# A change to a kernel

A Trainium2 kernel in Tile for eight cores. Each change is traced through the code before it is run; then its result is given, and at the end why.

## The inputs

From the reference program:

~~~python
D_MODEL = 1024
BATCH = 1
SEQ = 128
DEPTH = 2
DEC_BATCH = 1
DEC_SEQ = 512
PAST_LEN = 128
GRID_W = 64
N_MIXERS = 2
N_ATTN_LAYERS = (DEPTH + N_MIXERS - 1) // N_MIXERS
N_POOL_LAYERS = DEPTH // N_MIXERS
N_HEADS = 8
N_KV_HEADS = 2
HEAD_DIM = 128
GROUP = N_HEADS // N_KV_HEADS
QKV_DIM = (N_HEADS + 2 * N_KV_HEADS) * HEAD_DIM
ROPE_AXIS_DIM = HEAD_DIM // 2
ROPE_THETA = 10000.0
Q_BLOCK = 128
POOL_WINDOWS = (2, 4, 8, 16)
N_POOL_GROUPS = 4
POOL_GROUP_DIM = D_MODEL // N_POOL_GROUPS
PEER_HEADS = 8
PEER_N_KEYS = 128
PEER_N_EXPERTS = PEER_N_KEYS * PEER_N_KEYS
PEER_TOPK = 16
PEER_QUERY_DIM = 256
PEER_HALF = PEER_QUERY_DIM // 2
PEER_BLOCK = 128
EPS = 1e-6
kernel_name = "hybrid_dit_gqa_pool_peer_step"
_drawn_inputs = setup_float32
def setup_float32(seed: int = 0) -> dict:
    key = jax.random.key(0)
    ks = jax.random.split(key, 24)
    f32 = jnp.float32
    nrm = lambda k, shp: jax.random.normal(k, shp, f32)
    return {
        "x_prompt": nrm(ks[0], (BATCH, SEQ, D_MODEL)),
        "x_sample": nrm(ks[1], (DEC_BATCH, DEC_SEQ, D_MODEL)),
        "cache_k": nrm(ks[2], (DEC_BATCH, N_ATTN_LAYERS, PAST_LEN, N_KV_HEADS, HEAD_DIM)),
        "cache_v": nrm(ks[3], (DEC_BATCH, N_ATTN_LAYERS, PAST_LEN, N_KV_HEADS, HEAD_DIM)),
        "c": nrm(ks[4], (DEC_BATCH, D_MODEL)),
        "c_ctx": nrm(ks[5], (D_MODEL,)),
        "ada_w": nrm(ks[6], (DEPTH, D_MODEL, 6 * D_MODEL)) * (0.5 * D_MODEL ** -0.5),
        "ada_b": nrm(ks[7], (DEPTH, 6 * D_MODEL)) * 0.02,
        "norm_mix_g": 1.0 + 0.1 * nrm(ks[8], (DEPTH, D_MODEL)),
        "norm_ffn_g": 1.0 + 0.1 * nrm(ks[9], (DEPTH, D_MODEL)),
        "final_norm_g": 1.0 + 0.1 * nrm(ks[10], (D_MODEL,)),
        "attn_w_qkv": nrm(ks[11], (N_ATTN_LAYERS, D_MODEL, QKV_DIM)) * D_MODEL ** -0.5,
        "attn_q_norm_g": 1.0 + 0.1 * nrm(ks[12], (N_ATTN_LAYERS, HEAD_DIM)),
        "attn_k_norm_g": 1.0 + 0.1 * nrm(ks[13], (N_ATTN_LAYERS, HEAD_DIM)),
        "attn_w_o": nrm(ks[14], (N_ATTN_LAYERS, N_HEADS * HEAD_DIM, D_MODEL)) * (N_HEADS * HEAD_DIM) ** -0.5,
        "pool_w": nrm(ks[15], (N_POOL_LAYERS, N_POOL_GROUPS, POOL_GROUP_DIM, POOL_GROUP_DIM)) * POOL_GROUP_DIM ** -0.5,
        "pool_scale": 1.0 + 0.1 * nrm(ks[16], (N_POOL_LAYERS, D_MODEL)),
        "peer_wq": nrm(ks[17], (DEPTH, D_MODEL, PEER_HEADS * PEER_QUERY_DIM)) * D_MODEL ** -0.5,
        "peer_keys": nrm(ks[18], (DEPTH, PEER_HEADS, 2, PEER_N_KEYS, PEER_HALF)) * PEER_HALF ** -0.5,
        "peer_u": nrm(ks[19], (DEPTH, PEER_N_EXPERTS, D_MODEL)) * D_MODEL ** -0.5,
        "peer_v": nrm(ks[20], (DEPTH, PEER_N_EXPERTS, D_MODEL)),
    }
def setup_float32(seed=0):
    import zlib
    import numpy as np
    out = dict(_drawn_inputs(seed))
    spreads = {}
    factors = {'attn_q_norm_g': 2.679}
    for name, (base, spread) in spreads.items():
        noise = np.random.default_rng([zlib.crc32(name.encode()), seed]).standard_normal(out[name].shape)
        drawn = base * np.exp(spread * noise) if base else spread * noise
        out[name] = __import__('jax').numpy.asarray(drawn.astype(out[name].dtype))
    for name, factor in factors.items():
        out[name] = (out[name] * factor).astype(out[name].dtype)
    return out
def setup_inputs():
    return {k: jnp.asarray(v).astype(jnp.bfloat16) for k, v in setup_float32(0).items()}
~~~

## The kernel

This version passes the check below. Parts that the changes do not touch are left out, as marked.

~~~python
import numpy as np
import concourse.bass as bass
from concourse import mybir
from concourse.masks import make_identity
F32 = mybir.dt.float32
BF16 = mybir.dt.bfloat16
I32 = mybir.dt.int32
ACT = mybir.ActivationFunctionType
ALU = mybir.AluOpType
AX = mybir.AxisListType
GROUPS = [list(range(8))]
P = 128
D = 1024
DC = 8
NT = 640
TOK = 80
HT = TOK // 2
NPR = 16
EPS = 1e-6
RECTS = ((0, 1, 16), (1, 1, 8), (2, 2, 5), (4, 4, 3), (8, 8, 1))
NCAND = sum(na * nb for _, na, nb in RECTS)
# ... lines 22 to 38 left out
def rope_tables():
    n, half = 512, 32
    rows = n // 64
    row = np.repeat(np.arange(rows), 64).astype(np.float32)
# ... lines 43 to 49 left out
def pool_tables():
    out = np.zeros((8, 128, 3, 4, TOK), np.float32)
    for r in range(8):
        mine = own_tokens(r)
        index = {t: i for i, t in enumerate(mine)}
        edge = {}
        for o in range(8):
            if o == r:
                continue
            theirs = own_tokens(o)
            for i in range(16):
                edge[theirs[i]] = (1, o * 16 + i)
                edge[theirs[16 + i]] = (2, o * 16 + i)
        for c, (s, t) in enumerate(mine):
            n = 128 if s == 0 else 512
            for w, win in enumerate(WINDOWS):
                lo, hi = max(t - win // 2, 0), min(t + win // 2, n)
                for u in range(lo, hi):
                    if (s, u) in index:
                        out[r, index[(s, u)], 0, w, c] += 1.0 / (hi - lo)
                    else:
                        k, p = edge[(s, u)]
                        out[r, p, k, w, c] += 1.0 / (hi - lo)
                out[r, c, 0, w, c] -= 1.0
    return out
def kernel(tc, ins, outs):
    nc = tc.nc
    pid = nc.partition_id()
    kvh = pid // 4
    from contextlib import ExitStack
    with ExitStack() as es:
        cst = es.enter_context(tc.sbuf_pool(name="cst", bufs=1))
        wts = es.enter_context(tc.sbuf_pool(name="wts", bufs=1))
# ... lines 83 to 85 left out
        def bankpair():
            return psA.tile([P, 2, 512], F32, tag="A", name="pA")
# ... lines 88 to 90 left out
        def evac(out, in_):
            evac_turn[0] ^= 1
            if evac_turn[0]:
                nc.scalar.copy(out, in_)
            else:
                nc.vector.tensor_copy(out, in_)
        ident = cst.tile([P, P], BF16, name="ident")
        make_identity(nc, ident[:])
# ... lines 99 to 107 stand in the diff
        nc.vector.tensor_copy(iota_a[:], iota_i[:, 0:16].unsqueeze(2).to_broadcast([P, 16, 16]))
        iota_t = cst.tile([P, P, 8], BF16, name="iota_t")
        nc.vector.tensor_copy(iota_t[:], iota_i[:].unsqueeze(2).to_broadcast([P, P, 8]))
        code = cst.tile([P, NCAND], I32, name="code")
        at = 0
        for a0, na, nb in RECTS:
            nc.gpsimd.iota(
                code[:, at : at + na * nb].rearrange("p (a b) -> p a b", b=nb),
                pattern=[[16, na], [1, nb]], base=a0 * 16, channel_multiplier=0,
            )
            at += na * nb
# ... lines 119 to 212 stand in the diff
        nc.vector.tensor_copy(vec[:], pt[:, 0:P])
        sil = cst.tile([P, 2, DC], F32, name="sil")
        nc.scalar.activation(sil[:].rearrange("p a c -> p (a c)"), vec[:, 0:16], ACT.Silu)
        s4 = cst.tile([P, DC, 4], BF16, name="s4")
        silT = sil[:].rearrange("p a c -> p c a")
        nc.vector.tensor_copy(s4[:, :, 0:2], silT)
        nc.vector.tensor_tensor(s4[:, :, 2:4], silT, s4[:, :, 0:2], ALU.subtract)
        m_all = []
        def modulation_own(layer, aw):
            pm = bank()
            pmv = pm[:, 0:24].rearrange("p (b c) -> p b c", c=4)
            for b in range(6):
                for c in range(DC):
                    nc.tensor.matmul(pmv[:, b, :], aw[:, c, b * P : b * P + P], s4[:, c, :], start=c == 0, stop=c == DC - 1)
            ml = cst.tile([P, 6, 2], F32, name=f"ml{layer}")
            mb = cst.tile([P, 6, 2], F32, name=f"mb{layer}")
            nc.vector.tensor_tensor(
                mb[:], pmv[:, :, 0:2],
                vec[:, voff["ab"] + 6 * layer : voff["ab"] + 6 * layer + 6].unsqueeze(2).to_broadcast([P, 6, 2]), ALU.add)
            nc.vector.tensor_tensor(ml[:], pmv[:, :, 2:4], mb[:], ALU.add)
            return ml
        def modulation_gather(layer, ml):
            ma = cst.tile([P, 8, 12], F32, name=f"ma{layer}")
            with tc.collective(replica_groups=GROUPS, shared_outs=[ma[:]], sems=1) as cc:
                cc.remote_dma_broadcast_einops(ma[:], ml[:].rearrange("p b c -> p (b c)"), remote_sem=cc.sems[0], repeat="R p f -> S p R f")
                cc.wait_inc(cc.sems[0], 16, acquire=[ma[:]])
            m_all.append(ma[:].rearrange("p r (b c) -> p (r b) c", c=2))
        def mod(layer, k):
            return m_all[layer][:, k * DC : k * DC + DC, :]
        def expand(dst, src):
            nc.gpsimd.tensor_copy(dst[:, :, 0:NPR], src[:, :, 1:2].to_broadcast([P, DC, NPR]))
            nc.gpsimd.tensor_copy(dst[:, :, NPR:TOK], src[:, :, 0:1].to_broadcast([P, DC, TOK - NPR]))
        def scaled(layer, k, gkey, name):
            t = res.tile([P, DC, 2], F32, name=name)
            g = vec[:, voff[gkey] + DC * layer : voff[gkey] + DC * layer + DC].unsqueeze(2).to_broadcast([P, DC, 2])
            nc.gpsimd.tensor_scalar(t[:], mod(layer, k), 1.0, None, ALU.add)
            nc.gpsimd.tensor_tensor(t[:], t[:], g, ALU.mult)
            return t
        modulation_gather(0, modulation_own(0, adaw0))
# ... lines 252 to 262 stand in the diff
        for c in range(DC):
            pb = bank(BF16)
# ... lines 265 to 277 stand in the diff
        SC = float(P) ** -0.5
        nc.vector.tensor_scalar(gq[:, 0, :], gqb[:, 0, :], SC, None, ALU.mult)
        nc.vector.tensor_copy(gq[:, 1, :], gqb[:, 1, :])
        ssq = att.tile([P, 5, 2], F32, name="ssq")
        sk1 = att.tile([P, 1], F32, name="sk1")
        qraw = att.tile([P, 5, 2, P], F32, name="qraw")
        vall = att.tile([P, 5, P], BF16, name="vall")
        nk = att.tile([P, 2, P], BF16, name="nk")
        nv = att.tile([P, 2, P], BF16, name="nv")
        k1raw = att.tile([P, P], F32, name="k1raw")
        for i in range(5):
            pa = bankpair()
            for c in range(DC):
                nc.tensor.matmul(pa[:, 0, 0:384], hT[:, c, i * P : i * P + P], wq_sb[:, c, 0:384], start=c == 0, stop=c == DC - 1)
# ... lines 292 to 308 stand in the diff
                dst = qb[:, 0, j, :] if i == 0 else qraw[:, i, j, :]
                nc.vector.scalar_tensor_tensor(dst, qraw[:, i, j, :], ssq[:, i, j : j + 1], gq[:, j, :], ALU.mult, ALU.mult)
        nc.vector.scalar_tensor_tensor(nk[:, 1, :], k1raw[:], sk1[:], gq[:, 1, :], ALU.mult, ALU.mult)
        nc.gpsimd.tensor_copy(nk[:, 0, :], qb[:, 0, 1, :])
        nc.gpsimd.tensor_copy(nv[:, 0, :], vall[:, 0, :])
        nc.sync.dma_start(outs[2].rearrange("a b t h d -> (a b t) h d"), nk[:])
        nc.sync.dma_start(outs[3].rearrange("a b t h d -> (a b t) h d"), nv[:])
        t1 = att.tile([P, 4, 2, P], F32, name="t1")
        t2 = att.tile([P, 4, 2, P], F32, name="t2")
        for j in range(2):
            nc.gpsimd.tensor_tensor(t1[:, :, j, :], qraw[:, 1:5, j, :], rope[:, 0, :, :], ALU.mult)
            for s in range(2):
                src = qraw[:, 1:5, j, :].rearrange("p i (b s f) -> p i b s f", b=2, s=2)[:, :, :, 1 - s, :]
                dst = t2[:, :, j, :].rearrange("p i (b s f) -> p i b s f", b=2, s=2)[:, :, :, s, :]
# ... lines 323 to 328 left out
        pb = bank(BF16)
# ... lines 330 to 332 left out
        pb = bank(BF16)
# ... lines 334 to 345 left out
        for i in range(5):
            pa = bankpair()
            pr = att.tile([P, NT], BF16, name="pr", bufs=2)
# ... lines 349 to 369 left out
        pa = bankpair()
        nc.tensor.matmul(pa[:, 1, 0:P], vall[:, 0, :], pTp[:], start=True, stop=True)
        for c in range(5):
            nc.tensor.matmul(pa[:, 0, :], cv[:] if c == 0 else vall[:, c, :], pTs[:, c, :, :], start=c == 0, stop=c == 4)
        nc.vector.tensor_copy(oS[:, :, 0:16], pa[:, 1, 0:P].rearrange("p (s t) -> p s t", s=8))
        po = pa[:, 0, :].rearrange("p (s t) -> p s t", s=8)
        nc.scalar.copy(oS[:, :, 16:24], po[:, :, 0:8])
        nc.scalar.copy(oS[:, :, 24:32], po[:, :, 56:64])
        nc.vector.tensor_copy(oS[:, :, 32:80], po[:, :, 8:56])
        oR = att.tile([P, 8, TOK], BF16, name="oR")
# ... lines 380 to 389 stand in the diff
        for h in range(2):
            pm = bank()
            pmv = pm[:, 0 : 4 * TOK].rearrange("p (c t) -> p c t", t=TOK)
            for c in range(4):
                for r in range(8):
                    nc.tensor.matmul(pmv[:, c, :], w_o[:, r, (4 * h + c) * P : (4 * h + c) * P + P], oR[:, r, :], start=r == 0, stop=r == 7)
            sl = slice(4 * h, 4 * h + 4)
            nc.vector.tensor_tensor(xcur[:, sl, :], pmv, g1[:, sl, :], ALU.mult)
            nc.vector.tensor_tensor(xcur[:, sl, :], xcur[:, sl, :], x0[:, sl, :], ALU.add)
# ... lines 399 to 421 stand in the diff
            expand(t, src)
            return t
        def peer(layer, x):
# ... lines 425 to 445 stand in the diff
                nc.tensor.transpose(pb[:, p * P : p * P + P], keys_l[layer][:, p, :], ident[:])
            nc.scalar.copy(keysT[:].rearrange("p a n -> p (a n)"), pb[:, 0 : 2 * P])
            scr = pe.tile([P, 2, 2, 2, NT], BF16, name="scr", tag="gr0")
            qs = scr[:, 0]
            sp = scr[:, 1].rearrange("p a b t -> p (a b t)").bitcast(I32).rearrange("p (q i n) -> p q i n", q=2, i=5)
            scr2 = pe.tile([P, 2, 10, 16, 16], BF16, name="scr2", tag="gr1")
            iabx, eq = scr2[:, 0], scr2[:, 1]
            pq = [bankpair(), bankpair()]
# ... lines 454 to 465 left out
            for p in range(2):
                pa = bankpair()
# ... lines 468 to 471 left out
                for i0, n in ((0, 4), (4, 1)):
                    src = pa[:, i0 // 4, 0 : n * P].bitcast(I32).rearrange("p (i n) -> p i n", i=n)
                    nc.vector.scalar_tensor_tensor(
                        sp[:, p, i0 : i0 + n, :], src, -128,
                        iota_i[:].unsqueeze(1).to_broadcast([P, n, P]), ALU.bitwise_and, ALU.bitwise_or)
            acts = [pe.tile([P, 16, 8, HT], BF16, name="act", tag=f"act{h2}") for h2 in range(2)]
            def u_chunk(e):
                pa = bankpair()
                for c in range(DC):
                    for h2 in range(2):
                        nc.tensor.matmul(
# ... lines 483 to 501 stand in the diff
            at = 0
            for a0, na, nb in RECTS:
                o = c54[:, :, at : at + na * nb].rearrange("p i (a b) -> p i a b", b=nb)
                nc.vector.tensor_tensor(
                    o, v16[:, 0, :, a0 : a0 + na].unsqueeze(3).to_broadcast([P, 5, na, nb]),
                    v16[:, 1, :, 0:nb].unsqueeze(2).to_broadcast([P, 5, na, nb]), ALU.add)
                at += na * nb
# ... lines 509 to 524 stand in the diff
            nc.vector.tensor_scalar(ab[:, 0], wi, 4, 15, ALU.logical_shift_right, ALU.bitwise_and)
            nc.vector.tensor_scalar(ab[:, 1], wi, 15, None, ALU.bitwise_and)
            abb = sm.tile([P, 10, 16], BF16, name="abb", tag="abb")
            nc.vector.tensor_copy(abb[:], ab[:].rearrange("p q i k -> p (q i) k"))
            nc.vector.tensor_tensor(
                eq, abb[:].unsqueeze(2).to_broadcast([P, 10, 16, 16]),
                iota_a[:].unsqueeze(1).to_broadcast([P, 10, 16, 16]), ALU.is_equal)
            nc.vector.tensor_tensor(eq, eq, iabx, ALU.mult)
# ... lines 533 to 539 left out
            pb = bank(BF16)
# ... lines 541 to 545 left out
            with tc.collective(replica_groups=GROUPS, shared_outs=[ixg[:]], sems=1) as cc:
                inc = cc.remote_dma_broadcast_einops(
                    ixg[:], cT[:], remote_sem=cc.sems[0], rearrange="R (q k) (S t) -> S (R k) q t", sizes={"q": 3, "k": 16, "S": 8, "t": TOK})
                cc.wait_inc(cc.sems[0], inc, acquire=[ixg[:]])
            gr, gsds = [], []
            def g_batch(h2, t0):
                if t0 == 0:
                    gsds.append(pe.tile([P, P, HT], BF16, name="gsd", tag=f"gsd{h2}"))
                oh = sm.tile([P, 2, P, 8], BF16, name="oh", tag="oh", bufs=2)
                tt = h2 * HT + t0
                sel = lambda q: ixg[:, q, tt : tt + 8].unsqueeze(1).to_broadcast([P, P, 8])
                nc.vector.tensor_tensor(oh[:, 0], iota_t[:], sel(0), ALU.is_equal)
                nc.vector.tensor_tensor(oh[:, 1], iota_t[:], sel(1), ALU.is_equal)
                nc.vector.tensor_tensor(oh[:, 0], oh[:, 0], sel(2), ALU.mult)
                for b in range(2):
# ... lines 561 to 567 stand in the diff
                    inc = cc.remote_dma_broadcast_einops(
                        g[:].rearrange("p r i t -> p r (i t)"), gsds[h2][:].rearrange("p (s i) t -> p s (i t)", s=8),
                        remote_sem=cc.sems[0], rearrange="R p S f -> S p R f")
                    cc.wait_inc(cc.sems[0], inc, acquire=[g[:]])
                gr.append(g)
# ... lines 573 to 630 stand in the diff
                nc.tensor.matmul(pa[0:TOK, j // 2, (j % 2) * 256 : (j % 2) * 256 + 256], hb[:, 2 * j + k, :], pw[:, j, k, :], start=k == 0, stop=k == 1)
# ... lines 632 to 644 stand in the diff
            pmv = pm[:, 0 : 4 * TOK].rearrange("p (c t) -> p c t", t=TOK)
            for c4 in range(4):
                c = 4 * hf_ + c4
                w = c // 2
                nc.tensor.matmul(pmv[:, c4, :], y[:, c * P : c * P + P], mp[0:TOK, 0, w, :], start=True, stop=False)
                nc.tensor.matmul(pmv[:, c4, :], yp[:, c * P : c * P + P], mp[:, 1, w, :], start=False, stop=False)
                nc.tensor.matmul(pmv[:, c4, :], ys[:, c * P : c * P + P], mp[:, 2, w, :], start=False, stop=True)
# ... lines 652 to 659 stand in the diff
        yb = sm.tile([P, DC, TOK], BF16, name="yb", tag="sq")
        nc.vector.tensor_tensor(yb[:], yf[:], vec[:, voff["fg"] : voff["fg"] + DC].unsqueeze(2).to_broadcast([P, DC, TOK]), ALU.mult)
        pb = bank(BF16)
        for c in range(DC):
            nc.tensor.transpose(pb[0:TOK, c * P : c * P + P], yb[:, c, :], ident[:])
        yt = sm.tile([TOK, D], BF16, name="yt", tag="se")
        nc.vector.tensor_copy(yt[:], pb[0:TOK, :])
        ya = pe.tile([TOK, 8, D], BF16, name="ya", tag="act")
        with tc.collective(replica_groups=GROUPS, shared_outs=[ya[:]], sems=1) as cc:
            inc = cc.remote_dma_broadcast_einops(ya[:], yt[:], remote_sem=cc.sems[0], repeat="R t d -> S t R d")
            cc.wait_inc(cc.sems[0], inc, acquire=[ya[:]])
# ... lines 671 to 676 left out
~~~

## The check

Each version is built for the chip and then run in the instruction-level simulator with its race detector on. The run must end, and the outputs must be finite and agree with the reference within bounds. A version can fail by a data race, a semaphore race, a deadlock, NaN or inf, wrong values, a read of memory that it has not written, or a refusal by the build. The simulator fills memory that was never written with NaN and refuses most reads of bytes that still belong to an earlier tile. Tile gives a tile its slot at its first write; tiles of one tag take their slots in the order in which the code first writes them, while other ready work may be reordered; a deadlock over slots is found when the kernel is built.

## Change 1, to the kernel above

~~~diff
--- before.py
+++ after.py
@@ -99,9 +99,20 @@
         identf = cst.tile([P, P], F32, name="identf")
         make_identity(nc, identf[:])
         ones = cst.tile([P, P], BF16, name="ones")
-        nc.vector.memset(ones[:], 1.0)
+        nc.vector.memset(ones[:], 1.0 / D)
         eps_t = cst.tile([P, 1], F32, name="eps_t")
         nc.vector.memset(eps_t[:], EPS)
+        warm = cst.tile([P, 1], F32, name="warm")
+        def rsqrt_eps(out, in_):
+            nc.scalar.activation(out, in_, ACT.Sqrt, bias=eps_t[:])
+            nc.vector.reciprocal(out, out)
+        def load_table(func):
+            nc.scalar.activation(warm[:], eps_t[:], func)
+        def after(dma, inst):
+            tc.add_manual_dep(
+                dma.ins, inst.ins.name, mybir.DependencyInfo(mybir.DependencyClass.Sync, mybir.DependencyReason.DATA),
+                reason="bulk load behind the exchange")
+            return dma
         iota_i = cst.tile([P, P], I32, name="iota_i")
         nc.gpsimd.iota(iota_i[:], pattern=[[1, P]], base=0, channel_multiplier=0)
         iota_a = cst.tile([P, 16, 16], BF16, name="iota_a")
@@ -119,94 +130,92 @@
         rows = cst.tile([P, P], BF16, name="rows")
         nc.vector.memset(rows[:], 0.0)
         r8 = lambda ap: ap.flatten().rearrange("(r f) -> r f", f=P)
-        at = 0
         voff = {}
-        for key, ap in (
-            ("c", ins["c"][:, :]), ("ctx", ins["c_ctx"][:]), ("ab", ins["ada_b"][:, :]),
-            ("nm", ins["norm_mix_g"][:, :]), ("nf", ins["norm_ffn_g"][:, :]),
-            ("fg", ins["final_norm_g"][:]), ("ps", ins["pool_scale"][:, :]),
-        ):
+        nrow = [0]
+        def row(eng, key, ap):
             v = r8(ap)
             n = v.shape[0]
-            nc.sync.dma_start(rows[at : at + n, :], v)
-            voff[key] = at
-            at += n
-        nrow = at
+            eng.dma_start(rows[nrow[0] : nrow[0] + n, :], v)
+            voff[key] = nrow[0]
+            nrow[0] += n
         ap_ = es.enter_context(ExitStack())
         att = ap_.enter_context(tc.sbuf_pool(name="attn", bufs=1))
-        def load_ada(layer):
-            t = att.tile([P, DC, 768], BF16, name=f"adaw{layer}")
-            for h in range(2):
-                nc.sync.dma_start(
-                    t[:, 4 * h : 4 * h + 4, :],
-                    ins["ada_w"][layer, 512 * h : 512 * h + 512, :].rearrange("(c p) n -> p c n", p=P),
-                )
-            return t
-        adaw0 = load_ada(0)
+        def ada_tile(layer):
+            return att.tile([P, DC, 768], BF16, name=f"adaw{layer}", tag="adaw")
+        def load_ada(layer, t, h):
+            return nc.sync.dma_start(
+                t[:, 4 * h : 4 * h + 4, :],
+                ins["ada_w"][layer, 512 * h : 512 * h + 512, :].rearrange("(c p) n -> p c n", p=P))
         xt = att.tile([P, 5, D], BF16, name="xt")
+        adaw0 = ada_tile(0)
+        row(nc.sync, "c", ins["c"][:, :])
+        row(nc.scalar, "ctx", ins["c_ctx"][:])
+        load_ada(0, adaw0, 0)
         nc.scalar.dma_start(xt[:, 0, :], ins["x_prompt"][0, :, :])
+        row(nc.sync, "ab", ins["ada_b"][:, :])
+        row(nc.sync, "nm", ins["norm_mix_g"][:, :])
+        load_ada(0, adaw0, 1)
         nc.scalar.dma_start(xt[:, 1:5, :], ins["x_sample"][0].rearrange("(i p) d -> p i d", p=P))
+        row(nc.gpsimd, "nf", ins["norm_ffn_g"][:, :])
+        row(nc.gpsimd, "fg", ins["final_norm_g"][:])
+        row(nc.gpsimd, "ps", ins["pool_scale"][:, :])
         wq_sb = att.tile([P, DC, 640], BF16, name="wqkv")
         wsrc = ins["attn_w_qkv"][0].rearrange("(c p) n -> p c n", p=P)
         nc.sync.dma_start(wq_sb[:, :, 0:128], wsrc[:, :, bass.ds(pid * 128, 128)])
         nc.sync.dma_start(wq_sb[:, :, 128:256], wsrc[:, :, bass.ds(kvh * 128 + 1024, 128)])
         nc.sync.dma_start(wq_sb[:, :, 256:384], wsrc[:, :, bass.ds(kvh * 128 + 1280, 128)])
-        nc.sync.dma_start(wq_sb[:, :, 384:512], wsrc[:, :, 1152:1280])
-        nc.sync.dma_start(wq_sb[:, :, 512:640], wsrc[:, :, 1408:1536])
         xo = att.tile([TOK, D], BF16, name="xo")
-        nc.scalar.dma_start(xo[0:16, :], ins["x_prompt"][0, bass.ds(pid * 16, 16), :])
-        nc.scalar.dma_start(xo[16:24, :], ins["x_sample"][0, bass.ds(pid * 64, 8), :])
-        nc.scalar.dma_start(xo[24:32, :], ins["x_sample"][0, bass.ds(pid * 64 + 56, 8), :])
-        nc.scalar.dma_start(xo[32:80, :], ins["x_sample"][0, bass.ds(pid * 64 + 8, 48), :])
         ck = att.tile([P, P], BF16, name="ck")
         cv = att.tile([P, P], BF16, name="cv")
-        nc.scalar.dma_start(ck[:], ins["cache_k"][0, 0].rearrange("t h d -> t (h d)")[:, bass.ds(kvh * 128, 128)])
-        nc.scalar.dma_start(cv[:], ins["cache_v"][0, 0].rearrange("t h d -> t (h d)")[:, bass.ds(kvh * 128, 128)])
         gq = att.tile([P, 2, P], F32, name="gq")
         gqb = att.tile([P, 2, P], BF16, name="gqb")
-        nc.scalar.dma_start(gqb[:, 0, :], ins["attn_q_norm_g"][0:1, :].to_broadcast([P, P]))
-        nc.scalar.dma_start(gqb[:, 1, :], ins["attn_k_norm_g"][0:1, :].to_broadcast([P, P]))
         rope_d = nc.inline_tensor(rope_tables().reshape(128, 1024), name="ropetab")
         rope = att.tile([P, 2, 4, P], F32, name="rope")
-        nc.scalar.dma_start(rope[:].rearrange("p a b c -> p (a b c)"), rope_d[:, :])
-        pool_d = nc.inline_tensor(pool_tables().reshape(8 * 128, 3 * 4 * TOK), name="pooltab")
-        mpf = att.tile([P, 3 * 4 * TOK], F32, name="mpf")
-        nc.scalar.dma_start(mpf[:], pool_d[bass.ds(pid * 128, 128), :])
+        pool_d = nc.inline_tensor(pool_tables().reshape(8 * 128, 3 * 4 * TOK).astype(mybir.dt.np(BF16)), name="pooltab")
         mp = cst.tile([P, 3, 4, TOK], BF16, name="mp")
-        nc.gpsimd.tensor_copy(mp[:].rearrange("p a b c -> p (a b c)"), mpf[:])
         w_o = att.tile([P, 8, D], BF16, name="w_o")
-        nc.sync.dma_start(w_o[:], ins["attn_w_o"][0].rearrange("(r p) n -> p r n", p=P))
+        def late_loads(ready):
+            sy, sc = nc.sync, nc.scalar
+            out = [
+                sc.dma_start(gqb[:, 0, :], ins["attn_q_norm_g"][0:1, :].to_broadcast([P, P])),
+                sc.dma_start(gqb[:, 1, :], ins["attn_k_norm_g"][0:1, :].to_broadcast([P, P])),
+                sy.dma_start(wq_sb[:, :, 384:512], wsrc[:, :, 1152:1280]),
+                sy.dma_start(wq_sb[:, :, 512:640], wsrc[:, :, 1408:1536]),
+                sc.dma_start(rope[:].rearrange("p a b c -> p (a b c)"), rope_d[:, :]),
+                sc.dma_start(ck[:], ins["cache_k"][0, 0].rearrange("t h d -> t (h d)")[:, bass.ds(kvh * 128, 128)]),
+                sc.dma_start(cv[:], ins["cache_v"][0, 0].rearrange("t h d -> t (h d)")[:, bass.ds(kvh * 128, 128)]),
+                sy.dma_start(xo[0:16, :], ins["x_prompt"][0, bass.ds(pid * 16, 16), :]),
+                sy.dma_start(xo[16:24, :], ins["x_sample"][0, bass.ds(pid * 64, 8), :]),
+                sy.dma_start(xo[24:32, :], ins["x_sample"][0, bass.ds(pid * 64 + 56, 8), :]),
+                sy.dma_start(xo[32:80, :], ins["x_sample"][0, bass.ds(pid * 64 + 8, 48), :]),
+            ]
+            for d in out:
+                after(d, ready)
         wq_l, keys_l, u_l, v_l, u_t = {}, {}, {}, {}, {}
-        def load_q(layer):
+        def load_q(layer, behind):
             t = wts.tile([P, DC, 256], BF16, name="wqp", tag="wqp", bufs=1)
-            nc.sync.dma_start(t[:], ins["peer_wq"][layer].rearrange("(c p) n -> p c n", p=P))
+            after(nc.sync.dma_start(t[:], ins["peer_wq"][layer].rearrange("(c p) n -> p c n", p=P)), behind)
             k = wts.tile([P, 2, P], BF16, name="keys", tag="keys", bufs=1)
-            nc.sync.dma_start(k[:], ins["peer_keys"][layer, 0].rearrange("a n c -> n a c"))
+            after(nc.sync.dma_start(k[:], ins["peer_keys"][layer, 0].rearrange("a n c -> n a c")), behind)
             wq_l[layer], keys_l[layer] = t, k
-        def load_u(layer):
-            us = []
-            for e in range(8):
-                t = wts.tile([P, 2, D], BF16, name="un", tag="un", bufs=2)
-                nc.sync.dma_start(t[:], ins["peer_u"][layer, 256 * e : 256 * e + 256, :].rearrange("(i p) d -> p i d", p=P))
-                us.append(t)
-            u_l[layer] = us
-        def load_v(layer):
-            vs = []
-            for e in range(8):
-                t = pe.tile([P, 2, D], BF16, name="vn", tag="vn", bufs=8)
-                nc.sync.dma_start(t[:], ins["peer_v"][layer, 256 * e : 256 * e + 256, :].rearrange("(i p) d -> p i d", p=P))
-                vs.append(t)
-            v_l[layer] = vs
-        def transpose_u(layer):
-            uts = []
-            for e in range(16):
+        def load_u(layer, e, t, behind):
+            after(nc.sync.dma_start(t, ins["peer_u"][layer, 256 * e : 256 * e + 256, :].rearrange("(i p) d -> p i d", p=P)), behind)
+            u_l.setdefault(layer, {})[e] = t
+        def load_v(layer, e, behind):
+            t = pe.tile([P, 2, D], BF16, name="vn", tag="vn", bufs=8)
+            after(nc.sync.dma_start(t[:], ins["peer_v"][layer, 256 * e : 256 * e + 256, :].rearrange("(i p) d -> p i d", p=P)), behind)
+            v_l.setdefault(layer, []).append(t)
+        def transpose_u(layer, es_):
+            for e in es_:
                 pb = bank(BF16)
                 for c in range(DC):
                     nc.tensor.transpose(pb[:, c * P : c * P + P], u_l[layer][e // 2][:, e % 2, c * P : c * P + P], ident[:])
                 ut = wts.tile([P, DC, P], BF16, name="ut", tag="ut", bufs=16)
-                evac(ut[:].rearrange("p c e -> p (c e)"), pb[:])
-                uts.append(ut)
-            u_t[layer] = uts
+                if e % 5 in (1, 3):
+                    nc.scalar.copy(ut[:].rearrange("p c e -> p (c e)"), pb[:])
+                else:
+                    nc.vector.tensor_copy(ut[:].rearrange("p c e -> p (c e)"), pb[:])
+                u_t.setdefault(layer, []).append(ut)
         pt = bank(BF16)
         nc.tensor.transpose(pt[:, 0:P], rows[:], ident[:])
         vec = cst.tile([P, P], F32, name="vec")
@@ -252,11 +261,9 @@
         ss = att.tile([P, 5], F32, name="ss")
         junk = att.tile([P, D], BF16, name="junk", bufs=2)
         for i in range(5):
-            nc.scalar.activation(junk[:], xt[:, i, :], ACT.Square, accum_out=ss[:, i : i + 1])
-        std = att.tile([P, 5], F32, name="std")
-        nc.scalar.activation(std[:], ss[:], ACT.Sqrt, bias=eps_t[:], scale=1.0 / D)
+            nc.scalar.activation(junk[:], xt[:, i, :], ACT.Square, scale=float(D) ** -0.5, accum_out=ss[:, i : i + 1])
         rstd = att.tile([P, 5], F32, name="rstd")
-        nc.vector.reciprocal(rstd[:], std[:])
+        rsqrt_eps(rstd[:], ss[:])
         for i in range(5):
             nc.vector.tensor_scalar(xt[:, i, :], xt[:, i, :], rstd[:, i : i + 1], None, ALU.mult)
         hT = att.tile([P, DC, NT], BF16, name="hT")
@@ -265,13 +272,25 @@
             for i in range(5):
                 nc.tensor.transpose(pb[:, i * P : i * P + P], xt[:, i, c * P : c * P + P], ident[:])
             evac(hT[:, c, :], pb[:, 0:NT])
+        sA = scaled(0, 1, "nm", "sA0")
+        sh = mod(0, 0)
+        got = nc.vector.tensor_copy(gq[:, 0, 0:2], sA[:, 0, :])
+        late_loads(got)
+        for e in range(8):
+            t = att.tile([P, 2, D], BF16, name="un0", tag="un0", bufs=6)
+            load_u(0, e, t[:], got)
+        transpose_u(0, range(16))
+        after(nc.sync.dma_start(w_o[:], ins["attn_w_o"][0].rearrange("(r p) n -> p r n", p=P)), got)
+        after(nc.sync.dma_start(mp[:].rearrange("p a b c -> p (a b c)"), pool_d[bass.ds(pid * 128, 128), :]), got)
+        load_q(0, got)
+        adaw1 = ada_tile(1)
+        for h in range(2):
+            after(load_ada(1, adaw1, h), got)
         x0 = att.tile([P, DC, TOK], F32, name="x0")
         pb = bank(BF16)
         for c in range(DC):
             nc.tensor.transpose(pb[:, c * TOK : c * TOK + TOK], xo[:, c * P : c * P + P], ident[0:TOK, 0:TOK])
         nc.vector.tensor_copy(x0[:].rearrange("p c t -> p (c t)"), pb[:, 0 : DC * TOK])
-        sA = scaled(0, 1, "nm", "sA0")
-        sh = mod(0, 0)
         for c in range(DC):
             for lo, hi, k in ((0, 128, 1), (128, 640, 0)):
                 nc.vector.tensor_scalar(hT[:, c, lo:hi], hT[:, c, lo:hi], sA[:, c, k : k + 1], sh[:, c, k : k + 1], ALU.mult, ALU.add)
@@ -292,17 +311,15 @@
             if i == 0:
                 for c in range(DC):
                     nc.tensor.matmul(pa[:, 1, 0:256], hT[:, c, 0:P], wq_sb[:, c, 384:640], start=c == 0, stop=c == DC - 1)
-                nc.scalar.activation(junk[:, 0:P], pa[:, 1, 0:P], ACT.Square, accum_out=sk1[:])
+                nc.scalar.activation(junk[:, 0:P], pa[:, 1, 0:P], ACT.Square, scale=float(P) ** -0.5, accum_out=sk1[:])
                 nc.vector.tensor_copy(k1raw[:], pa[:, 1, 0:P])
                 nc.vector.tensor_copy(nv[:, 1, :], pa[:, 1, P : 2 * P])
             for j in range(2):
-                nc.scalar.activation(junk[:, 0:P], pa[:, 0, j * P : j * P + P], ACT.Square, accum_out=ssq[:, i, j : j + 1])
+                nc.scalar.activation(junk[:, 0:P], pa[:, 0, j * P : j * P + P], ACT.Square, scale=float(P) ** -0.5, accum_out=ssq[:, i, j : j + 1])
             nc.vector.tensor_copy(qraw[:, i, :, :], pa[:, 0, 0:256].rearrange("p (a b) -> p a b", a=2))
             nc.scalar.copy(vall[:, i, :], pa[:, 0, 256:384])
-        nc.scalar.activation(ssq[:], ssq[:], ACT.Sqrt, bias=eps_t[:], scale=1.0 / P)
-        nc.scalar.activation(sk1[:], sk1[:], ACT.Sqrt, bias=eps_t[:], scale=1.0 / P)
-        nc.vector.reciprocal(ssq[:], ssq[:])
-        nc.vector.reciprocal(sk1[:], sk1[:])
+        rsqrt_eps(ssq[:], ssq[:])
+        rsqrt_eps(sk1[:], sk1[:])
         qb = att.tile([P, 5, 2, P], BF16, name="qb")
         for i in range(5):
             for j in range(2):
@@ -380,10 +397,7 @@
         with tc.collective(replica_groups=GROUPS, shared_outs=[oR[:]], sems=1) as cc:
             inc = cc.remote_dma_broadcast_einops(oR[:], oS[:], remote_sem=cc.sems[0], rearrange="R p S f -> S p R f")
             cc.wait_inc(cc.sems[0], inc, acquire=[oR[:]])
-        load_q(0)
-        load_u(0)
-        transpose_u(0)
-        ml1 = modulation_own(1, load_ada(1))
+        ml1 = modulation_own(1, adaw1)
         xcur = res.tile([P, DC, TOK], F32, name="x1", tag="x", bufs=2)
         g1 = att.tile([P, DC, TOK], F32, name="g1e")
         expand(g1, mod(0, 2))
@@ -399,23 +413,23 @@
         ap_.close()
         pe = es.enter_context(tc.sbuf_pool(name="peer", bufs=1, reuse_waits="tile"))
         sm = es.enter_context(tc.sbuf_pool(name="small", bufs=1, reuse_waits="tile"))
-        load_v(0)
         def rms(x):
+            load_table(ACT.Sqrt)
             sq = sm.tile([P, DC, TOK], BF16, name="sq", tag="sq")
-            nc.scalar.activation(sq[:], x[:], ACT.Square)
             pm = bank()
+            for c0 in range(0, DC, 4):
+                nc.scalar.activation(sq[:, c0 : c0 + 4], x[:, c0 : c0 + 4], ACT.Square)
             for c in range(DC):
                 nc.tensor.matmul(pm[:, 0:TOK], ones[:], sq[:, c, :], start=c == 0, stop=c == DC - 1)
             r = sm.tile([P, TOK], F32, name="rr", tag="rr")
-            nc.scalar.activation(r[:], pm[:, 0:TOK], ACT.Sqrt, bias=eps_t[:], scale=1.0 / D)
-            nc.vector.reciprocal(r[:], r[:])
+            rsqrt_eps(r[:], pm[:, 0:TOK])
             return r
-        def modulated(x, se, she, name):
+        def modulated(x, se, she, hi, name):
+            h = sm.tile([P, DC, TOK], F32, name=name, tag="hmod")
+            nc.vector.tensor_tensor(h[:], x[:], se[:], ALU.mult)
             r = rms(x)
-            h = sm.tile([P, DC, TOK], F32, name=name, tag="hmod")
-            nc.vector.tensor_tensor(h[:], x[:], r[:].unsqueeze(1).to_broadcast([P, DC, TOK]), ALU.mult)
-            nc.vector.tensor_tensor(h[:], h[:], se[:], ALU.mult)
-            nc.vector.tensor_tensor(h[:], h[:], she[:], ALU.add)
+            nc.vector.tensor_tensor(h[:], h[:], r[:].unsqueeze(1).to_broadcast([P, DC, TOK]), ALU.mult)
+            nc.vector.tensor_tensor(hi, h[:], she[:], ALU.add)
             return h
         def expanded(src, tag):
             t = sm.tile([P, DC, TOK], F32, name=tag, tag=tag, bufs=1)
@@ -425,21 +439,23 @@
             se = expanded(scaled(layer, 4, "nf", f"sF{layer}"), "se")
             she = expanded(mod(layer, 3), "she")
             g2 = expanded(mod(layer, 5), "g2e")
-            h = modulated(x, se, she, "hF")
-            hs = sm.tile([P, 2, DC * TOK], BF16, name="hs", tag="hs")
-            hf = h[:].rearrange("p c t -> p (c t)")
-            nc.vector.tensor_copy(hs[:, 0, :], hf)
-            nc.vector.tensor_tensor(hs[:, 1, :], hf, hs[:, 0, :], ALU.subtract)
+            hs = sm.tile([P, 2, DC, TOK], BF16, name="hs", tag="hs")
+            h = modulated(x, se, she, hs[:, 0], "hF")
+            nc.gpsimd.tensor_tensor(h[:], h[:], she[:], ALU.add)
+            nc.vector.tensor_tensor(hs[:, 1], h[:], hs[:, 0], ALU.subtract)
             hh = pe.tile([P, 8, DC, TOK], BF16, name="hh", tag="hh")
             hl = pe.tile([P, 8, DC, TOK], BF16, name="hl", tag="gsd0")
             with tc.collective(replica_groups=GROUPS, shared_outs=[hh[:], hl[:]], sems=2) as cc:
                 for k, dst in enumerate((hh, hl)):
                     inc = cc.remote_dma_broadcast_einops(
-                        dst[:].rearrange("p r c t -> p r (c t)"), hs[:, k, :], remote_sem=cc.sems[k], repeat="R p f -> S p R f")
+                        dst[:].rearrange("p r c t -> p r (c t)"), hs[:, k].rearrange("p c t -> p (c t)"), remote_sem=cc.sems[k], repeat="R p f -> S p R f")
                 for k, dst in enumerate((hh, hl)):
                     cc.wait_inc(cc.sems[k], inc, acquire=[dst[:]])
             if layer == 0:
                 modulation_gather(1, ml1)
+            load_table(ACT.Gelu)
+            if layer == 1:
+                transpose_u(1, range(11, 16))
             keysT = sm.tile([P, 2, P], BF16, name="keysT", tag="keysT")
             pb = bank(BF16)
             for p in range(2):
@@ -483,19 +499,23 @@
                             pa[:, h2, 0:320], u_t[layer][e][:, c, :], hh[:, :, c, h2 * HT : h2 * HT + HT],
                             start=c == 0, stop=c == DC - 1)
                 for h2 in range(2):
-                    nc.scalar.activation(acts[h2][:, e].rearrange("p r t -> p (r t)"), pa[:, h2, 0:320], ACT.Gelu)
-            for e in range(5):
+                    done = nc.scalar.activation(acts[h2][:, e].rearrange("p r t -> p (r t)"), pa[:, h2, 0:320], ACT.Gelu)
+                if e < 8:
+                    load_v(layer, e, done)
+            for e in range(6):
                 u_chunk(e)
             v16 = sm.tile([P, 2, 5, 16], F32, name="v16", tag="v16")
             c54 = sm.tile([P, 5, NCAND], F32, name="c54", tag="c54")
             w16 = sm.tile([P, 5, 16], F32, name="w16", tag="w16")
-            tmp = sm.tile([P, P], F32, name="tmp", tag="tmp", bufs=2)
+            def top16(out, scores):
+                for o, v in zip(out, scores):
+                    nc.vector.max(o[:, 0:8], v)
+                for o, v in zip(out, scores):
+                    nc.vector.match_replace(v, o[:, 0:8], v, -3.0e38)
+                for o, v in zip(out, scores):
+                    nc.vector.max(o[:, 8:16], v)
             for p in range(2):
-                for i in range(5):
-                    s = sp[:, p, i, :].bitcast(F32)
-                    nc.vector.max(v16[:, p, i, 0:8], s)
-                    nc.vector.match_replace(tmp[:], v16[:, p, i, 0:8], s, -3.0e38)
-                    nc.vector.max(v16[:, p, i, 8:16], tmp[:])
+                top16([v16[:, p, i, :] for i in range(5)], [sp[:, p, i, :].bitcast(F32) for i in range(5)])
             iab = sm.tile([P, 2, 5, 16], I32, name="iab", tag="iab")
             nc.vector.tensor_scalar(iab[:], v16[:].bitcast(I32), 127, None, ALU.bitwise_and)
             nc.scalar.copy(iabx, iab[:].rearrange("p q i a -> p (q i) a").unsqueeze(3).to_broadcast([P, 10, 16, 16]))
@@ -509,16 +529,13 @@
             ci = c54[:].bitcast(I32)
             nc.vector.scalar_tensor_tensor(
                 ci, ci, -256, code[:].unsqueeze(1).to_broadcast([P, 5, NCAND]), ALU.bitwise_and, ALU.bitwise_or)
-            for i in range(5):
-                nc.vector.max(w16[:, i, 0:8], c54[:, i, :])
-                nc.vector.match_replace(tmp[:, 0:NCAND], w16[:, i, 0:8], c54[:, i, :], -3.0e38)
-                nc.vector.max(w16[:, i, 8:16], tmp[:, 0:NCAND])
+            top16([w16[:, i, :] for i in range(5)], [c54[:, i, :] for i in range(5)])
             comb = sm.tile([P, 5, 3, 16], BF16, name="comb", tag="comb")
             ge = sm.tile([P, 5, 16], F32, name="ge", tag="ge")
             gs = sm.tile([P, 5], F32, name="gs", tag="gs")
             nc.vector.tensor_tensor(ge[:], w16[:], w16[:, :, 0:1].to_broadcast([P, 5, 16]), ALU.subtract)
             nc.scalar.activation(ge[:], ge[:], ACT.Exp)
-            for e in range(5, 8):
+            for e in range(6, 7):
                 u_chunk(e)
             wi = w16[:].bitcast(I32)
             ab = sm.tile([P, 2, 5, 16], I32, name="ab", tag="ab")
@@ -561,7 +578,7 @@
                     pb = bank()
                     for u in range(4):
                         nc.tensor.matmul(pb[:, u * P : u * P + P], oh[:, 1, :, 4 * b + u], oh[:, 0, :, 4 * b + u], start=True, stop=True)
-                    evac(gsds[h2][:, :, t0 + 4 * b : t0 + 4 * b + 4], pb[:].rearrange("p (u i) -> p i u", u=4))
+                    nc.scalar.copy(gsds[h2][:, :, t0 + 4 * b : t0 + 4 * b + 4], pb[:].rearrange("p (u i) -> p i u", u=4))
             def g_send(h2):
                 g = pe.tile([P, 8, 16, HT], BF16, name="gr", tag=f"gr{h2}")
                 with tc.collective(replica_groups=GROUPS, shared_outs=[g[:]], sems=1) as cc:
@@ -573,58 +590,75 @@
             def gate(h2):
                 for e in range(16):
                     nc.vector.tensor_tensor(acts[h2][:, e], acts[h2][:, e], gr[h2][:, :, e, :], ALU.mult)
-            for e in range(8, 11):
-                u_chunk(e)
-            for k in range(5):
-                u_chunk(11 + k)
-                g_batch(0, 8 * k)
-            g_send(0)
-            for k in range(5):
-                g_batch(1, 8 * k)
-            g_send(1)
+            plan = [7, 8, (0, 0), 9, (0, 8), (0, 16), 10, (0, 24), (0, 32), 11, (1, 0), (1, 8), 12, (1, 16), (1, 24), 13, (1, 32), 14, 15]
+            for step in plan:
+                if isinstance(step, int):
+                    u_chunk(step)
+                else:
+                    g_batch(*step)
+                    if step[1] == 32:
+                        g_send(step[0])
             gate(0)
             gate(1)
             pr = sm.tile([P, DC, TOK], F32, name="pr", tag="hmod")
-            for h2 in range(2):
-                for c0 in range(0, DC, 2):
-                    pa = bankpair()
-                    for c in range(2):
-                        for e in range(16):
-                            nc.tensor.matmul(
-                                pa[:, c, 0:320], v_l[layer][e // 2][:, e % 2, (c0 + c) * P : (c0 + c) * P + P],
-                                acts[h2][:, e].rearrange("p r t -> p (r t)"), start=e == 0, stop=e == 15)
-                    ps_ = sm.tile([P, 8, 2, HT], BF16, name="ps_", tag=("se", "she")[c0 // 2 % 2])
-                    nc.scalar.copy(ps_[:].rearrange("p s c t -> p c s t"), pa[:, :, 0:320].rearrange("p c (s t) -> p c s t", s=8))
-                    rv = sm.tile([P, 8, 2, HT], BF16, name="rv", tag=("hs", "sq")[c0 // 2 % 2])
-                    with tc.collective(replica_groups=GROUPS, shared_outs=[rv[:]], sems=1) as cc:
-                        inc = cc.remote_dma_broadcast_einops(
-                            rv[:].rearrange("p r c t -> p r (c t)"), ps_[:].rearrange("p s c t -> p s (c t)"),
-                            remote_sem=cc.sems[0], rearrange="R p S f -> S p R f")
-                        cc.wait_inc(cc.sems[0], inc, acquire=[rv[:]])
-                    nc.vector.tensor_reduce(
-                        pr[:, c0 : c0 + 2, h2 * HT : h2 * HT + HT], rv[:].rearrange("p r c t -> p c t r"), AX.X, ALU.add)
             xn = res.tile([P, DC, TOK], F32, name=f"xp{layer}", tag="x", bufs=2)
-            nc.vector.tensor_tensor(xn[:], pr[:], g2[:], ALU.mult)
-            nc.vector.tensor_tensor(xn[:], xn[:], x[:], ALU.add)
+            pieces = [(h2, c0) for h2 in range(2) for c0 in range(0, DC, 2)]
+            rvs = []
+            def reduce_piece(k):
+                h2, c0 = pieces[k]
+                sl = (slice(None), slice(c0, c0 + 2), slice(h2 * HT, h2 * HT + HT))
+                nc.vector.tensor_reduce(pr[sl], rvs[k][:].rearrange("p r c t -> p c t r"), AX.X, ALU.add)
+                nc.vector.tensor_tensor(xn[sl], pr[sl], g2[sl], ALU.mult)
+                nc.vector.tensor_tensor(xn[sl], xn[sl], x[sl], ALU.add)
+            for k, (h2, c0) in enumerate(pieces):
+                pa = bankpair()
+                for c in range(2):
+                    for e in range(16):
+                        nc.tensor.matmul(
+                            pa[:, c, 0:320], v_l[layer][e // 2][:, e % 2, (c0 + c) * P : (c0 + c) * P + P],
+                            acts[h2][:, e].rearrange("p r t -> p (r t)"), start=e == 0, stop=e == 15)
+                ps_ = sm.tile([P, 8, 2, HT], BF16, name="ps_", tag=("se", "she")[k % 2])
+                done = nc.scalar.copy(ps_[:].rearrange("p s c t -> p c s t"), pa[:, :, 0:320].rearrange("p c (s t) -> p c s t", s=8))
+                rv = sm.tile([P, 8, 2, HT], BF16, name="rv", tag=("hs", "sq")[k % 2])
+                with tc.collective(replica_groups=GROUPS, shared_outs=[rv[:]], sems=1) as cc:
+                    inc = cc.remote_dma_broadcast_einops(
+                        rv[:].rearrange("p r c t -> p r (c t)"), ps_[:].rearrange("p s c t -> p s (c t)"),
+                        remote_sem=cc.sems[0], rearrange="R p S f -> S p R f")
+                    cc.wait_inc(cc.sems[0], inc, acquire=[rv[:]])
+                rvs.append(rv)
+                if layer == 0 and k < 7:
+                    prefetch(k, done)
+                if k:
+                    reduce_piece(k - 1)
+            if layer == 0:
+                transpose_u(1, range(0, 5))
+            reduce_piece(7)
             return xn
+        pf = {}
+        def prefetch(k, behind):
+            if k == 0:
+                pf["pw"] = pe.tile([P, 4, 2, 256], BF16, name="pw", tag="gr0")
+                for j in range(4):
+                    after(nc.sync.dma_start(pf["pw"][:, j, :, :], ins["pool_w"][0, j].rearrange("(k p) n -> p k n", p=P)), behind)
+                for e in (6, 7):
+                    load_u(1, e, wts.tile([P, 2, D], BF16, name="un", tag="un", bufs=2)[:], behind)
+            else:
+                if k in (1, 3, 5):
+                    pf["u"] = pe.tile([P, 2, 2, D], BF16, name="un1", tag={1: "hh", 3: "gsd0", 5: "gsd1"}[k])
+                load_u(1, k - 1, pf["u"][:, 1 - k % 2], behind)
+                if k == 6:
+                    load_q(1, behind)
         MAN = {mybir.EngineType.PE, mybir.EngineType.Activation, mybir.EngineType.DVE}
-        with tc.manual_schedule(engines=MAN):
-            xcur = peer(0, xcur)
-        load_q(1)
-        load_u(1)
-        transpose_u(1)
-        load_v(1)
-        pw = pe.tile([P, 4, 2, 256], BF16, name="pw", tag="gr0")
-        for j in range(4):
-            nc.sync.dma_start(pw[:, j, :, :], ins["pool_w"][0, j].rearrange("(k p) n -> p k n", p=P))
+        ms = es.enter_context(tc.manual_schedule(engines=MAN))
+        xcur = peer(0, xcur)
+        pw = pf["pw"]
         se = expanded(scaled(1, 1, "nm", "sM1"), "se")
         she = expanded(mod(1, 0), "she")
         gp = res.tile([P, DC, 2], F32, name="gp")
         nc.gpsimd.tensor_tensor(gp[:], mod(1, 2), vec[:, voff["ps"] : voff["ps"] + DC].unsqueeze(2).to_broadcast([P, DC, 2]), ALU.mult)
         g1p = expanded(gp, "g2e")
-        h = modulated(xcur, se, she, "hP")
         hb = sm.tile([P, DC, TOK], BF16, name="hb", tag="hs")
-        nc.vector.tensor_copy(hb[:], h[:])
+        modulated(xcur, se, she, hb[:], "hP")
         pa = bankpair()
         for j in range(4):
             for k in range(2):
@@ -632,13 +666,14 @@
         y = sm.tile([TOK, D], BF16, name="y", tag="hmod")
         nc.scalar.copy(y[:, 0:512], pa[0:TOK, 0, :])
         nc.vector.tensor_copy(y[:, 512:1024], pa[0:TOK, 1, :])
-        yp = pe.tile([P, D], BF16, name="yp", tag="gsd0")
-        ys = pe.tile([P, D], BF16, name="ys", tag="gsd1")
+        yp = pe.tile([P, D], BF16, name="yp", tag="gr1")
+        ys = sm.tile([P, D], BF16, name="ys", tag="oh", bufs=2)
         with tc.collective(replica_groups=GROUPS, shared_outs=[yp[:], ys[:]], sems=2) as cc:
             for k, dst in enumerate((yp, ys)):
                 inc = cc.remote_dma_broadcast_einops(dst[:], y[16 * k : 16 * k + 16, :], remote_sem=cc.sems[k], repeat="R t d -> S (R t) d")
             for k, dst in enumerate((yp, ys)):
                 cc.wait_inc(cc.sems[k], inc, acquire=[dst[:]])
+        transpose_u(1, range(5, 11))
         xn = res.tile([P, DC, TOK], F32, name="x3", tag="x", bufs=2)
         for hf_ in range(2):
             pm = bank()
@@ -652,8 +687,7 @@
             sl = slice(4 * hf_, 4 * hf_ + 4)
             nc.vector.tensor_tensor(xn[:, sl, :], pmv, g1p[:, sl, :], ALU.mult)
             nc.vector.tensor_tensor(xn[:, sl, :], xn[:, sl, :], xcur[:, sl, :], ALU.add)
-        with tc.manual_schedule(engines=MAN):
-            xcur = peer(1, xn)
+        xcur = peer(1, xn)
         r = rms(xcur)
         yf = sm.tile([P, DC, TOK], F32, name="yf", tag="hmod")
         nc.vector.tensor_tensor(yf[:], xcur[:], r[:].unsqueeze(1).to_broadcast([P, DC, TOK]), ALU.mult)
~~~

### Trace

1. Hunks in order.
 - 99: `ones` becomes 1/D; `warm`, `rsqrt_eps`, `load_table`, `after` are new.
 - 119: rows load through `row` on three queues; `adaw` is one tag; late loads are deferred; `mp` is loaded as BF16 directly; `load_u`, `load_v`, `transpose_u` are cut into pieces.
 - 252, 292: the Square scale carries the mean.
 - 265: `got`, `un0` (6 bufs), the early transposes, `w_o`, `mp`, `load_q`, `adaw1`.
 - 380: the old loads are dropped.
 - 399 to 425: `rms`, `modulated`, `hs` as 4-D, `load_table`, `transpose_u(1, 11..15)`.
 - 483 to 561: `load_v` inside `u_chunk`, `top16` in place, ScalarE copies.
 - 573: `plan`, delayed `reduce_piece`, `prefetch` into tags gr0, hh, gsd0, gsd1, un; the manual schedule stays open to the end.
 - 632: `yp` in gr1, `ys` in oh.

2. Scales. 1/1024 is a power of two, exact in BF16, so `pm` holds the mean and `rsqrt_eps` adds eps to it, as before. Square with `scale=float(D) ** -0.5` gives (x/32)^2; the Trainium skill's ScalarE page gives `func(scale * in + bias)`, so the accumulated sum is the mean. For heads, P**-0.5 squared is 1/128. The printed uses of `ones` are all in `rms`; whether the left-out attention lines use it cannot be seen.

3. Rows. The order c, ctx, ab, nm, nf, fg, ps is unchanged: 0, 8, 16 and so on, so `vec[:, 0:16]` still holds c and ctx. The zero memset precedes all the DMAs in code, and `pt` transposes after the last `row`. Nothing printed reads the old integer `nrow`. Closed.

4. `adaw` has one slot. Does `adaw1` overwrite weights still in use? The readers of `adaw0` are in `modulation_own(0, adaw0)`, written before `ada_tile(1)`. `adaw1` is read by `modulation_own(1, adaw1)` before `ap_.close()`. The one slot turns over cleanly.

5. `got` copies `sA[:, 0, :]`, [P,2] F32, into `gq[:, 0, 0:2]`. `sA` needs `modulation_gather(0, ...)`, which is emitted earlier. The dummy values are replaced by `nc.vector.tensor_scalar(gq[:, 0, :], gqb[:, 0, :], ...)` before use. Could waiting on `got` close a cycle? It needs the gather, whose inputs are `adaw0`, c, ctx, ab and nm, none of them behind `got`. `xo`, `ck`, `rope`, `gqb` and the second K/V weights are written by `late_loads` before their printed reads. The argument order in `after` matches the documented from-instruction and to-name form. No cycle.

6. `un0`: 8 tiles in 6 slots. Trips 0..5 fill slots; trip 6 waits for tile 0, read by transposes 0 and 1; trip 7 waits for tile 1, read by 2 and 3. Those transposes need `un0` data and a bank released by earlier copies. `ut` has 16 slots for 16 first writes. A later bank user, `x0`, needs `xo` and a bank released by earlier copies. No wait points forward.

7. Attention space: growth is 24576 for `un0`, less 12288 for one `adaw`, 3840 for `mpf` and 32 for `std`, so +8416. The printed tiles of att come to about 125 KB, wts 4096+512+8192+32768=45568, cst and res about 14 KB: near 184 KB of about 208 KB. The left-out att tiles cannot be added, but the gap exceeds the margin that calls for exact bytes.

8. `modulated`: `h = x*se`, then `h *= r`, then `hi = h + she` in BF16. GpSimd then adds `she` to `h` in SBUF, and `hs[:, 1]` is `h - hi`. The GpSimd write comes after the DVE read of `h` in code, so Tile orders it. High and low parts sum to the same value as before, up to fp32 rounding. Operands are SBUF on GpSimd; legal.

9. `top16` writes `v` over itself. `max` on all five rows fills 0:8, `match_replace(v, o[:, 0:8], v, -3.0e38)` replaces eight entries, the last `max` takes 8:16. Source and destination are the same bytes, not a shifted overlap, so the split-port hazard of the VectorE page does not arise. Is `sp` or `c54` wanted afterwards? Indices come from `v16` and `w16` bits; printed lines read neither again. Left-out lines 533 to 539 are not visible.

10. `u_chunk` coverage: 0..5, 6, then `plan` has 7, 8, 9, 10, 11, 12, 13, 14, 15. Batches (0,0)..(0,32) and (1,0)..(1,32) are all present, and `g_send` follows each 32. `load_v` runs for e=0..7 in order, so `v_l[layer][e // 2]` is right. Layer 1 reuses vn slots whose last readers are the layer 0 piece matmuls.

11. Delayed reduction. Piece k writes `rv` in hs or sq by k%2. Trip 0: hs. Trip 1: sq, then `reduce_piece(0)`. Trip 2 needs hs: its reader, `reduce_piece(0)`, was issued in trip 1. Trip 7 needs sq: `reduce_piece(5)` came in trip 6. The last is `reduce_piece(7)` after the loop. Had the delay been two, the manual order would have locked; it is one. `xn` takes the second x slot while x stays readable; x3 later takes the slot of x1, whose last read is `reduce_piece(7)`.

12. `prefetch`. k=0 writes `pw` to gr0 after `gate(0)` has read g, and u tiles 6 and 7 to `un`, otherwise unused now. k=1,2 write u 0,1 to hh halves 0,1 (`1 - k % 2`); k=3,4 write u 2,3 to gsd0; k=5,6 write u 4,5 to gsd1. Layer 0's last hh reader is chunk 15; gsd0 and gsd1 are last read by `g_send`. All precede the pieces.

13. Do these slots return before layer 1 wants them? Layer 1 `hh` needs u 0,1, read by transposes 0..3, in `range(0, 5)`. `hl` in gsd0 needs u 2,3, transposes 4..7, done by `range(5, 11)`. gsd1 needs u 4,5, transposes 8..11; 11 is in `range(11, 16)`, after the hh collective but before `g_batch(1, 0)`. u 6,7 feed 12..15 in the same range. `pw` is read before layer 1's `scr` takes gr0. Every `ut` slot e was last read by layer 0 chunk e. `u_t` is appended 0..4, 5..10, 11..15, in order, and chunk 11 of layer 1 comes later.

14. Open manual schedule. PE, ScalarE and VectorE run in code order through the pool block and the end. hb (hs) follows `reduce_piece(6)`; hP (hmod) follows the last use of `pr`; y (hmod) follows hP; `ys` in oh follows the tenth `oh`; `yp` in gr1 follows `gate(1)`; `yf`, `yb`, `yt` follow `reduce_piece(7)`. No first write waits on a later reader. `ms` is entered after the pools and so leaves before them.

15. PSUM: `transpose_u` and the g copies go out by ScalarE or VectorE, as the PSUM page permits, and each bank's copy follows its transposes in code, so Tile separates them. The `g_batch` copy moves to ScalarE only.

16. Weighing. The riskiest new access is un1 in hh, gsd0 and gsd1 against layer 1's collectives; it closes with `transpose_u(1, range(5, 11))` standing before `peer(1, xn)` and, for gsd1, with `range(11, 16)` standing before `g_batch(1, 0)`. What remains is unseen space, unseen uses of `ones` and the unseen lines 533 to 539. The forecast is a pass.

Verdict before the run: it passes the check (chance of passing: 80 in 100).

### Result

The version passed the check.

## Why change 1 passed

A near version produced NaN or inf:

~~~text
concourse.bass_interp.WorkerFailure: Worker process crashed during simulation: 1 (exit code 1), 2 (exit code 1), 3 (exit code 1), 4 (exit code 1), 5 (exit code 1), 6 (exit code 1), 7 (exit code 1), 8 (exit code 1)
Worker 1 raised bass_rust.NonfiniteError: pB_314 has 81920 nan elements, 100%
(The other workers' errors are in this exception's `raised`, and on stderr.)
~~~

From that version to this one:

~~~diff
--- before.py
+++ after.py
@@ -273,9 +273,4 @@
                 nc.tensor.transpose(pb[:, i * P : i * P + P], xt[:, i, c * P : c * P + P], ident[:])
             evac(hT[:, c, :], pb[:, 0:NT])
-        x0 = att.tile([P, DC, TOK], F32, name="x0")
-        pb = bank(BF16)
-        for c in range(DC):
-            nc.tensor.transpose(pb[:, c * TOK : c * TOK + TOK], xo[:, c * P : c * P + P], ident[0:TOK, 0:TOK])
-        nc.vector.tensor_copy(x0[:].rearrange("p c t -> p (c t)"), pb[:, 0 : DC * TOK])
         sA = scaled(0, 1, "nm", "sA0")
         sh = mod(0, 0)
@@ -292,4 +287,9 @@
         for h in range(2):
             after(load_ada(1, adaw1, h), got)
+        x0 = att.tile([P, DC, TOK], F32, name="x0")
+        pb = bank(BF16)
+        for c in range(DC):
+            nc.tensor.transpose(pb[:, c * TOK : c * TOK + TOK], xo[:, c * P : c * P + P], ident[0:TOK, 0:TOK])
+        nc.vector.tensor_copy(x0[:].rearrange("p c t -> p (c t)"), pb[:, 0 : DC * TOK])
         for c in range(DC):
             for lo, hi, k in ((0, 128, 1), (128, 640, 0)):
~~~

The easiest place to break was the moved load of `xo`. Change 1 takes its four DMAs out of the early loads and puts them in `late_loads(ready)`, called only after `got` exists. The reader is `nc.tensor.transpose(pb[:, c * TOK : c * TOK + TOK], xo[:, c * P : c * P + P], ident[0:TOK, 0:TOK])`.

Tile takes dependencies from the order in which the code writes accesses, so a read written before all the writes to its tile waits for nothing. In the near version the `x0` block stands before `sA = scaled(...)`, and so before `late_loads(got)`: the transposes read an `xo` that nothing has filled. The check fills unwritten memory with NaN, and the message reports `pB_314 has 81920 nan elements, 100%`. That count is 128 x 8 x 80 = 81920, the size of `pb[:, 0 : DC * TOK]`, and the `hT` banks' `pb[:, 0:NT]` has the same size. The `hT` lines are the same in both versions and only the `x0` block moves, so the tile is the `x0` bank, though the message does not name `xo`.

In the passing version the block follows `late_loads(got)`, and each transpose waits for the loads. The four DMAs cover rows 0:16, 16:24, 24:32 and 32:80, all 80. The rule comes from the code's order and the check's NaN fill.

The later reuse of hh and gsd0 holds because `transpose_u(1, range(0, 5))` and `transpose_u(1, range(5, 11))` precede `peer(1, xn)`; that of gsd1 holds because `range(11, 16)`, inside `peer(1, xn)`, precedes `g_batch`.

On a chip. No chip run of this version is shown, and a pass in the simulator leaves that open.

The trace in hindsight. Step 5 decided it: "`xo`, `ck`, `rope`, `gqb` and the second K/V weights are written by `late_loads` before their printed reads". That is the closing fact, though step 16 ranked the hh, gsd0 and gsd1 reuse as riskier and did not single out `xo`.

Step 10's counts hold: 16 chunks and ten batches.

Step 5 is false in its list of the gather's inputs, "`adaw0`, c, ctx, ab and nm". `nc.tensor.transpose(pt[:, 0:P], rows[:], ident[:])` reads all seven row loads, so nf, fg and ps belong in it too; none of them is behind `got`, so there is still no cycle.

Step 6 is false in "No wait points forward". The loads of `un0` tiles 6 and 7 wait for transposes 0 to 3, which are written after the load loop; those transposes do not need tiles 6 and 7, so the wait closes no cycle.

Step 11's aside "Had the delay been two, the manual order would have locked" is not shown by the code: `reduce_piece(0)` needs from the pieces only the `rv` of piece 0, which is sent two trips earlier.

Step 7 rested on left-out att tiles and step 9 on lines 533 to 539; step 2 left open the unseen uses of `ones`. The pass settles space and finds no fault from the other two in the simulator.

To carry over. When loads are moved later in a Tile kernel, check that every reader of each moved tile is written after the new place of its load, since a read written first gets no wait.
